# A change to a kernel

A Trainium2 kernel in Tile. Each change is traced through the code before it is run; then its result is given, and at the end why.

## The inputs

From the reference program:

~~~python
D_MODEL = 1024
BATCH = 1
SEQ = 1024
DEPTH = 1
MEM_LEN = 256
NORM_EPS = 1e-6
MASK_VALUE = -1e30
TINY = 1e-30
HG_HEADS = 4
HG_DK = 128
HG_DV = 128
HG_WIDTH = HG_HEADS * HG_DK
HG_VWIDTH = HG_HEADS * HG_DV
HG_CHUNK = 64
DA_HEADS = 4
DA_DK = 64
DA_DV = 2 * DA_DK
DA_WIDTH = DA_HEADS * 2 * DA_DK
DA_VWIDTH = DA_HEADS * DA_DV
Q_BLOCK = 128
ALIBI_MAX_BIAS = 8.0
RW_HEADS = 8
RW_HEAD = 64
RW_WIDTH = RW_HEADS * RW_HEAD
RW_DECAY_RANK = 64
RW_A_RANK = 64
RW_GATE_RANK = 128
RW_COLS = 3 * RW_WIDTH + RW_DECAY_RANK + RW_A_RANK + RW_GATE_RANK
RW_GN_EPS = 64e-5
RW_SPLITS = (RW_WIDTH, 2 * RW_WIDTH, 3 * RW_WIDTH, 3 * RW_WIDTH + RW_DECAY_RANK,
             3 * RW_WIDTH + RW_DECAY_RANK + RW_A_RANK)
N_BRANCH = 3
BRANCH_WIDTH = 512
OFF_HG_F = HG_WIDTH
OFF_HG_I = 2 * HG_WIDTH
OFF_HG_G = OFF_HG_I + HG_VWIDTH
OFF_DA_Q = OFF_HG_G + HG_VWIDTH
OFF_DA_K = OFF_DA_Q + DA_WIDTH
OFF_DA_V = OFF_DA_K + DA_WIDTH
OFF_RW = OFF_DA_V + DA_VWIDTH
XA_HEADS = 4
D_FF = 2816
~~~

The reference program's inputs, by name, type and shape:

~~~text
x: float32 [1, 1024, 1024]
mem: float32 [1, 256, 1024]
norm_mix_g: float32 [1, 1024]
w_in: float32 [1, 1024, 8448]
b_gate: float32 [1, 3072]
hgrn_lb_param: float32 [1, 512]
hgrn_norm_g: float32 [1, 512]
diff_lambda: float32 [1, 4, 64]
diff_subln_g: float32 [1, 128]
rwkv_mu: float32 [1, 1792]
rwkv_w0: float32 [1, 512]
rwkv_w_up: float32 [1, 64, 512]
rwkv_a0: float32 [1, 512]
rwkv_a_up: float32 [1, 64, 512]
rwkv_g_up: float32 [1, 128, 512]
rwkv_k_k: float32 [1, 512]
rwkv_k_a: float32 [1, 512]
rwkv_r_k: float32 [1, 8, 64]
rwkv_ln_g: float32 [1, 512]
rwkv_ln_b: float32 [1, 512]
w_branch: float32 [1, 3, 512, 1024]
w_out: float32 [1, 1024, 1024]
norm_xa_g: float32 [1, 1024]
norm_mem_g: float32 [1, 1024]
xa_wq: float32 [1, 1024, 1024]
xa_wkv: float32 [1, 1024, 2048]
xa_wo: float32 [1, 1024, 1024]
norm_ffn_g: float32 [1, 1024]
ffn_w_up: float32 [1, 1024, 5632]
ffn_conv_w: float32 [1, 3, 2816]
ffn_conv_b: float32 [1, 2816]
ffn_w_down: float32 [1, 2816, 1024]
final_norm_g: float32 [1024]
~~~

## The kernel

This version passes the check below. Parts that the changes do not touch are left out, as marked.

~~~python
import itertools
import math
from contextlib import ExitStack
import numpy as np
import concourse.bacc as _bacc
import concourse.bass as bass
import concourse.tile as tile
from concourse import mybir
from concourse.bass_utils import run_bass_kernel_spmd
F32 = mybir.dt.float32
F32R = mybir.dt.float32r
U8 = mybir.dt.uint8
BF16 = mybir.dt.bfloat16
AF = mybir.ActivationFunctionType
ALU = mybir.AluOpType
AX = mybir.AxisListType
PSUM = bass.MemoryType.PSUM
P = 128
S = 1024
DM = 1024
NK = 8
# ... lines 22 to 28 stand in the diff
    ("norm_mix_g", 8), ("norm_xa_g", 8), ("norm_mem_g", 8), ("norm_ffn_g", 8), ("b_gate", 24),
    ("hgrn_lb_param", 4), ("hgrn_norm_g", 4), ("diff_subln_g", 1), ("rwkv_mu", 14), ("rwkv_w0", 4),
    ("rwkv_a0", 4), ("rwkv_k_k", 4), ("rwkv_k_a", 4), ("rwkv_r_k", 4), ("rwkv_ln_g", 4), ("rwkv_ln_b", 4),
):
    PROWS[_name] = (_n, _cnt)
    _n += _cnt
NPROWS = _n
def shape_consts():
    f = np.float32
    c = {}
    c["c_ident"] = np.eye(128, dtype=f)
    i = np.arange(128)[:, None] % 64
    t = np.arange(64)[None, :]
    c["c_rwmask"] = np.concatenate([(i < t), (i <= t)], axis=1).astype(f)
    c["c_eye32"] = np.eye(32, dtype=f).reshape(1, 1024)
    head = (np.arange(128)[:, None] // 64 == np.arange(2)[None, :]).astype(f)
    c["c_ind"] = head
    c["c_blk"] = head @ head.T
# ... lines 47 to 59 left out
class K:
    def __init__(self, tc, I, ctx):
        self.tc, self.nc, self.I, self.ctx = tc, tc.nc, I, ctx
    def setup(self):
        nc, tc, I, ctx = self.nc, self.tc, self.I, self.ctx
# ... lines 65 to 72 left out
        with tc.tile_pool(name="rows", bufs=1) as rp:
# ... lines 74 to 90 left out
    def open_w(self, ctx, raw=2, hi=2, lo=2):
        self.wp = ctx.enter_context(self.tc.tile_pool(name="w", bufs=1))
        self.wb = (raw, hi, lo)
    def wsplit(self, src, nk, n, tag=""):
        nc, wp = self.nc, self.wp
        raw = wp.tile([P, nk, n], F32, tag="raw" + tag, name="raw", bufs=self.wb[0])
        nc.sync.dma_start(out=raw, in_=src.rearrange("(k p) n -> p k n", p=P))
        hi = wp.tile([P, nk, n], F32R, tag="whi" + tag, name="whi", bufs=self.wb[1])
        lo = wp.tile([P, nk, n], F32R, tag="wlo" + tag, name="wlo", bufs=self.wb[2])
        nc.scalar.copy(out=hi, in_=raw)
# ... lines 101 to 104 left out
    def job(self, src, evac, xhi, xlo, nk=NK):
        nc = self.nc
        hi, lo = self.wsplit(src, nk, P)
        ps = self.dps.tile([P, 1024], F32, tag="d", name="ps_d")
        for k in range(nk):
            for h in range(2):
                o = ps[:, 512 * h:512 * h + 512]
                nc.tensor.matmul(o, lhsT=hi[:, k, :], rhs=xhi(k, h), start=(k == 0), stop=False)
                yield
                nc.tensor.matmul(o, lhsT=hi[:, k, :], rhs=xlo(k, h), start=False, stop=False)
                yield
            for h in range(2):
# ... lines 117 to 120 left out
                yield
# ... lines 122 to 126 left out
    stream = iter(())
    fed = 0
    def feed(self, n, after):
        with self.tc.issue_after(after.ins):
            for _ in range(n):
                next(self.stream, None)
        self.fed += n
    def upto(self, n):
        while self.fed < n:
            next(self.stream, None)
            self.fed += 1
    def fill(self, n):
        for _ in range(n):
            next(self.stream, None)
        self.fed += n
    def drain(self):
        for _ in self.stream:
            pass
    def norm_tile(self, pool, xt, out, nm):
# ... lines 146 to 149 left out
        nc.gpsimd.tensor_scalar(out=ms, in0=ms, scalar1=1.0 / DM, scalar2=1e-6, op0=ALU.mult, op1=ALU.add)
# ... lines 151 to 163 left out
    def make_hT(self, pool):
# ... lines 165 to 168 left out
        with tc.tile_pool(name="xin", bufs=5) as xp:
            for h in range(2):
                xs = []
                for j in range(4):
                    i = 4 * h + j
                    xt = xp.tile([P, DM], F32, tag="xt", name="xt", bufs=4)
                    nc.sync.dma_start(out=xt, in_=self.I["x"][0, P * i:P * i + P, :])
                    xn = xp.tile([P, DM], F32, tag="xn", name="xn", bufs=6)
                    self.norm_tile(xp, xt, xn, "x")
                    xs.append(xn)
                self.transp_split(xs, "norm_mix_g", self.hT[0][h], self.hT[1][h], 4)
    def w_in(self, c0, n=P):
        return self.I["w_in"][0, :, c0:c0 + n]
    def rwkv(self, o_dram, gate_jobs):
        nc, tc, I = self.nc, self.tc, self.I
        V, A, G, T = nc.vector, nc.scalar, nc.gpsimd, nc.tensor
        with ExitStack() as ctx:
            sp = ctx.enter_context(tc.tile_pool(name="rws", bufs=1))
            bp = ctx.enter_context(tc.tile_pool(name="rwb", bufs=1))
            dp = ctx.enter_context(tc.tile_pool(name="rwd", bufs=2, space=bass.MemoryType.DRAM))
# ... lines 189 to 206 stand in the diff
            for o, n, a, b in ((omu, "rwkv_mu", -1.0, 1.0), (hw0, "rwkv_w0", 0.5, 0.0), (ha0, "rwkv_a0", 0.5, 0.0),
                               (nkk, "rwkv_k_k", -1.0, 0.0), (hkk, "rwkv_k_k", 0.5, 0.0),
                               (hka, "rwkv_k_a", 0.5, 0.0), (cka, "rwkv_k_a", -0.5, 1.0)):
                G.tensor_scalar(out=o, in0=self.pcs(n), scalar1=a, scalar2=b, op0=ALU.mult, op1=ALU.add)
            c2 = 0.5 * math.exp(-0.5)
            hv = (slice(0, 64), slice(64, 128))
            ch = lambda x: x.rearrange("p (c t) -> p c t", t=64)
            halves = (slice(0, 512), slice(512, 1024))
            def tl(tag, shape=None, bufs=1, dt=F32):
                return bp.tile(shape or [P, S], dt, tag=tag, name=tag, bufs=bufs)
            def zjob(c0, mi, out):
                def evac(ps):
                    t1 = tl("t1", [P, S + 1])
                    V.memset(t1[:, 0:1], 0.0)
                    A.activation(out=t1[:, 1:], in_=ps, func=AF.Identity, scale=self.pc("rwkv_mu", mi))
                    V.scalar_tensor_tensor(out=out(), in0=ps, scalar=omu[:, mi:mi + 1], in1=t1[:, 0:S], op0=ALU.mult, op1=ALU.add)
                yield from self.job(self.w_in(OFF_RW + c0), evac, self.hhi, self.hlo)
            def zshift(c0, mi, out):
                for _ in zjob(c0, mi, lambda: out):
                    pass
            def mm2(out, lhsT, rhs, start=True, stop=True):
                for e in range(2):
                    i = T.matmul(out[hv[e]], lhsT=lhsT[hv[e]], rhs=rhs[hv[e]], start=start, stop=stop, tile_position=(64 * e, 64 * e))
                return i
            def turn(src, evac, g0=0, g1=2, n=6):
                for g in range(g0, g1):
                    ps = self.mps.tile([P, 512], F32, tag="m", name="ps_turn")
                    for c in range(8):
                        i = mm2(ps[:, 64 * c:64 * c + 64], src[:, 8 * (g - g0) + c, :], idd)
                    self.feed(n, i)
                    evac(g, ps.rearrange("p (c t) -> p c t", t=64))
            wa_dram = dp.tile([2, 4, P, S], F32, name="wa_dram", bufs=1)
            g_dram = dp.tile([4, P, S], F32, name="g_dram", bufs=1)
            wu = tl("Vt", [P, 2, 512])
# ... lines 241 to 247 stand in the diff
                wuh, wul = wus[:, 0], wus[:, 1]
                A.copy(out=wuh, in_=wu)
                V.tensor_tensor(out=wul, in0=wu, in1=wuh.bitcast(F32), op=ALU.subtract)
                wdad = tl("Y")
                zshift(1536, 12, wdad)
                A.activation(out=wdad[0:64, :], in_=wdad[0:64, :], func=AF.Tanh)
                xs = tl("E", [P, 2, S], dt=F32R)
                for j, (a, b) in enumerate(((hv[0], hv[1]), (hv[1], hv[0]))):
                    A.copy(out=xs[a, j, :], in_=wdad[a, :])
                    V.tensor_tensor(out=xs[b, j, :], in0=wdad[a, :], in1=xs[a, j, :].bitcast(F32), op=ALU.subtract)
                yield
                for p in range(4):
                    for j, (a, bias) in enumerate(((hv[0], hw0), (hv[1], ha0))):
                        cs = slice(P * p, P * p + P)
                        for h, hs in enumerate(halves):
                            ps = self.mps.tile([P, 512], F32, tag="m", name="ps_up")
                            T.matmul(ps, lhsT=wuh[:, j, cs], rhs=xs[:, j, hs], start=True, stop=False)
                            i = T.matmul(ps, lhsT=wul[a, j, cs], rhs=xs[a, j, hs], start=False, stop=True)
# ... lines 266 to 269 left out
            def code_gates():
# ... lines 271 to 273 left out
                V.tensor_scalar(out=sgd, in0=sgd, scalar1=0.5, scalar2=0.5, op0=ALU.mult, op1=ALU.add)
                yield
                for p in range(4):
                    for h, hs in enumerate(halves):
                        ps = self.mps.tile([P, 512], F32, tag="m", name="ps_g")
                        i = T.matmul(ps, lhsT=gup[:, P * p:P * p + P], rhs=sgd[:, hs], start=True, stop=True)
                        self.feed(8, i)
                        g_ = tl(f"o{h + 1}", [P, 512])
                        A.copy(out=g_, in_=ps)
                        nc.sync.dma_start(out=g_dram[p, :, hs], in_=g_)
            Z = [{} for _ in range(4)]
            def zj(p, n):
                c0, mi = {"k": (512, 4), "r": (0, 0), "v": (1024, 8)}[n]
                def new():
                    Z[p][n] = tl(n)
                    return Z[p][n]
                yield from zjob(c0 + P * p, mi + p, new)
            def run(*jobs):
                for j in jobs:
                    for _ in j:
                        pass
            def pre_k(p):
                pp = slice(p, p + 1)
                W = Z[p]
                k_ = W["k"]
                thw, tha = tl("thw"), tl("tha")
# ... lines 300 to 306 stand in the diff
                gin = tl("gin")
                A.activation(out=gin, in_=thw, func=AF.Exp, scale=c2)
                gC = W["gC"] = tl("gC", [P, 16], bufs=2)
                V.tensor_copy(out=gC, in_=gam[:, :, 64])
                sq = tl("tmpa")
# ... lines 312 to 324 stand in the diff
                V.reciprocal(out=rinv, in_=rinv)
                A.activation(out=tha, in_=tha, func=AF.Identity, scale=hka[:, pp], bias=cka[:, pp])
                V.tensor_tensor(out=k_, in0=k_, in1=tha, op=ALU.mult)
                ma = mid_a(p, W)
                next(ma)
                V.tensor_tensor(out=Kt, in0=ch(k_), in1=ch(gin), op=ALU.mult)
                yield
                yield from ma
            def pre_rv(p):
                W = Z[p]
                k_, r_, v_, gam, AR = (W[n] for n in ("k", "r", "v", "gam", "AR"))
                V.tensor_tensor(out=AR[:, :, 1, :], in0=ch(r_), in1=gam[:, :, 1:65], op=ALU.mult)
                V.scalar_tensor_tensor(out=r_, in0=r_, scalar=self.pc("rwkv_r_k", p), in1=k_, op0=ALU.mult, op1=ALU.mult)
                bonus = W["bonus"] = dp.tile([P, S], F32, tag="bonus", name="bonus")
                bv = tl("t1")
                for hs in halves:
                    ps = self.mps.tile([P, 512], F32, tag="m", name="ps_b")
                    i = T.matmul(ps, lhsT=blk, rhs=r_[:, hs], start=True, stop=True)
# ... lines 343 to 345 left out
            def mid_a(p, W):
                AR, B, rinv = W["AR"], W["B"], W["rinv"]
                Ea = tl("Ea", [P, 16, 64])
                for g in range(2):
                    ps = self.mps.tile([P, 512], F32, tag="m", name="ps_pa")
                    for j in range(8):
                        i = mm2(ps[:, 64 * j:64 * j + 64], B[:, 8 * g + j, :], AR[:, 8 * g + j, 0, :])
                    self.feed(8, i)
                    for j in range(8):
                        c = 8 * g + j
                        V.scalar_tensor_tensor(out=Ea[:, c, :], in0=ps[:, 64 * j:64 * j + 64], scalar=rinv[:, c:c + 1],
                                               in1=mask[:, 0:64], op0=ALU.mult, op1=ALU.mult)
                scr = dp.tile([2, 2, 16, 32, 32], F32, tag="scr", name="scr")
                for e in range(2):
                    for b in range(2):
                        a = 64 * e + 32 * b
                        nc.sync.dma_start(out=scr[e, b].rearrange("c i t -> i c t"), in_=Ea[a:a + 32, :, 32 * b:32 * b + 32])
                D, Q, X = tl("thw", [64, 32, 32]), tl("tha", [64, 32, 32]), tl("tmpa", [64, 1024])
                nc.sync.dma_start(out=D, in_=scr.rearrange("e b c i t -> (e b c) i t"))
                nc.sync.dma_start(out=Q.rearrange("p i t -> p (i t)"), in_=I["c_eye32"].to_broadcast([64, 1024]))
                for i in range(31):
                    n, m = i + 1, 31 - i
                    x3 = X[:, 0:n * m].rearrange("p (a b) -> p a b", b=m)
                    V.tensor_tensor(out=x3, in0=Q[:, 0:n, i:i + 1].to_broadcast([64, n, m]),
                                    in1=D[:, i:i + 1, n:32].to_broadcast([64, n, m]), op=ALU.mult)
# ... lines 371 to 388 stand in the diff
                    A.copy(out=Td[a:a + 32], in_=ps3[a:a + 32])
                ps = self.mps.tile([P, 512], F32, tag="m", name="ps_m1")
                ps3 = ps.rearrange("p (c t) -> p c t", t=32)
                for c in range(16):
                    for a in (0, 64):
                        i = T.matmul(ps3[a + 32:a + 64, c, :], lhsT=Ea[a:a + 32, c, 32:64], rhs=Td[a:a + 32, c, :],
                                     start=True, stop=True, tile_position=(a, a + 32))
                self.feed(8, i)
                for a in (0, 64):
                    A.copy(out=M1[a + 32:a + 64], in_=ps3[a + 32:a + 64])
                ps = self.mps.tile([P, 512], F32, tag="m", name="ps_g1")
# ... lines 400 to 410 stand in the diff
                AR, B, Kt, rinv, v_ = W["AR"], W["B"], W["K"], W["rinv"], W["v"]
                Vt, Ktt = W["V"], W["Kt"] = tl("Vt", [P, 16, 64]), tl("Ktt", [P, 16, 64])
                E = W["E"] = tl("E", [P, 16, 320])
                turn(ch(v_), lambda g, ps: A.copy(out=Vt[:, 8 * g:8 * g + 8, :], in_=ps), n=0)
                yield
                turn(AR[:, :, 0, :], lambda g, ps: A.copy(out=E[:, 8 * g:8 * g + 8, 128:192], in_=ps))
                ARc = AR.rearrange("p c j t -> p c (j t)")
                for g in range(4):
                    ps = self.mps.tile([P, 512], F32, tag="m", name="ps_pk")
                    for j in range(4):
                        i = mm2(ps[:, P * j:P * j + P], Kt[:, 4 * g + j, :], ARc[:, 4 * g + j, :])
                    self.feed(6, i)
                    V.tensor_tensor(out=E[:, 4 * g:4 * g + 4, 192:320], in0=ps.rearrange("p (j t) -> p j t", t=128),
                                    in1=mask.unsqueeze(1).to_broadcast([P, 4, P]), op=ALU.mult)
                G.tensor_copy(out=AR[:, :, 0, :], in_=idd.unsqueeze(1).to_broadcast([P, 16, 64]))
                turn(B, lambda g, ps: V.tensor_tensor(out=E[:, 8 * g:8 * g + 8, 0:64], in0=ps,
                                                      in1=rinv[:, 8 * g:8 * g + 8].unsqueeze(2).to_broadcast([P, 8, 64]), op=ALU.mult))
                turn(Kt, lambda g, ps: A.copy(out=Ktt[:, 8 * g:8 * g + 8, :], in_=ps))
                for g in range(2):
                    ps = self.mps.tile([P, 512], F32, tag="m", name="ps_pr")
                    for j in range(8):
                        i = mm2(ps[:, 64 * j:64 * j + 64], B[:, 8 * g + j, :], AR[:, 8 * g + j, 1, :])
                    self.feed(6, i)
                    for j in range(8):
                        c = 8 * g + j
# ... lines 436 to 442 stand in the diff
                    for j in range(8):
                        i = mm2(ps[:, 64 * j:64 * j + 64], E[:, 8 * g + j, 192:256], Vt[:, 8 * g + j, :])
                    self.feed(6, i)
                    A.copy(out=E[:, 8 * g:8 * g + 8, 192:256], in_=ps.rearrange("p (c t) -> p c t", t=64))
                for g in range(4):
                    ps = self.mps.tile([P, 512], F32, tag="m", name="ps_TA")
                    for j in range(4):
                        i = mm2(ps[:, P * j:P * j + P], TT[:, 4 * g + j, :], E[:, 4 * g + j, 128:256])
                    self.feed(6, i)
                    A.copy(out=E[:, 4 * g:4 * g + 4, 128:256], in_=ps.rearrange("p (j t) -> p j t", t=128))
                for g in range(4):
                    ps = self.mps.tile([P, 512], F32, tag="m", name="ps_M")
                    for j in range(4):
                        i = mm2(ps[:, P * j:P * j + P], E[:, 4 * g + j, 128:192], E[:, 4 * g + j, 0:128])
                    self.feed(6, i)
                    V.tensor_tensor(out=ARc[:, 4 * g:4 * g + 4, :], in0=ps.rearrange("p (j t) -> p j t", t=128),
                                    in1=ARc[:, 4 * g:4 * g + 4, :], op=ALU.add)
            def chain(p, W):
                AR, E, Vt, Ktt, gC = (W[n] for n in ("AR", "E", "V", "Kt", "gC"))
                S_ = W["Y"] = tl("Y", [P, 16, 64])
                def outputs(g):
                    ps = self.mps.tile([P, 512], F32, tag="m", name="ps_Y")
                    for j in range(8):
                        c, o = 8 * g + j, ps[:, 64 * j:64 * j + 64]
                        mm2(o, E[:, c, 256:320], Vt[:, c, :], stop=False)
                        i = mm2(o, E[:, c, 64:128], E[:, c, 192:256], start=False, stop=(c == 0))
                        if c:
                            i = mm2(o, AR[:, c, 1, :], S_[:, c, :], start=False)
                    self.feed(6, i)
                    A.copy(out=S_[:, 8 * g:8 * g + 8, :], in_=ps.rearrange("p (c t) -> p c t", t=64))
                for c in range(15):
                    ps = cps.tile([P, 512], F32, tag="c", name="ps_c")[:, 0:64]
                    mm2(ps, Ktt[:, c, :], Vt[:, c, :], stop=False)
                    i = mm2(ps, E[:, c, 0:64], E[:, c, 192:256], start=False, stop=(c == 0))
                    if c:
                        i = mm2(ps, AR[:, c, 0, :], S_[:, c, :], start=False)
                    self.feed(2, i)
                    V.tensor_scalar(out=S_[:, c + 1, :], in0=ps, scalar1=gC[:, c:c + 1], scalar2=None, op0=ALU.mult)
                    if c == 8:
                        outputs(0)
                outputs(1)
            def out(p, W):
                for g in range(2):
                    Y = W["Y"][:, 8 * g:8 * g + 8, :]
                    hs = halves[g]
                    st, st2 = tl("gst", [P, 8]), tl("gst2", [P, 8])
                    V.tensor_reduce(out=st, in_=Y, op=ALU.add, axis=AX.X)
                    G.tensor_scalar(out=st, in0=st, scalar1=-1.0 / 64, scalar2=None, op0=ALU.mult)
                    V.tensor_tensor(out=Y, in0=Y, in1=st.unsqueeze(2).to_broadcast([P, 8, 64]), op=ALU.add)
                    yq = tl("o2", [P, 8, 64])
                    A.activation(out=yq, in_=Y, func=AF.Square)
                    V.tensor_reduce(out=st2, in_=yq, op=ALU.add, axis=AX.X)
                    G.tensor_scalar(out=st2, in0=st2, scalar1=1.0 / 64, scalar2=64e-5, op0=ALU.mult, op1=ALU.add)
# ... lines 496 to 498 left out
                    nc.sync.dma_start(out=bv, in_=W["bonus"][:, hs])
# ... lines 500 to 502 left out
                    G.tensor_tensor(out=o, in0=o, in1=bv, op=ALU.add)
                    g_ = tl("o1", [P, 512])
                    nc.sync.dma_start(out=g_, in_=g_dram[p, :, hs])
                    G.tensor_tensor(out=o, in0=o, in1=g_, op=ALU.mult)
                    nc.sync.dma_start(out=o_dram[p, :, hs], in_=o)
            ng = [0]
            def gates(n):
                js = range(ng[0], ng[0] + n)
                ng[0] += n
                return gate_jobs(js)
            cg, co = code_gates(), codes()
            next(co)
            run(zj(0, "k"))
            self.stream = itertools.chain(zj(0, "r"), zj(0, "v"))
            run(co)
            self.drain()
            self.stream = gates(GA)
            pk = pre_k(0)
            next(pk)
# ... lines 522 to 547 stand in the diff
                    run(pk)
            self.drain()
    def gate_jobs(self, pool, th_dram, js):
        nc = self.nc
        if not hasattr(self, "hb"):
            self.hb = self.cp.tile([P, 24], F32, name="hbgate")
            nc.gpsimd.tensor_scalar(out=self.hb, in0=self.pcs("b_gate"), scalar1=0.5, scalar2=None, op0=ALU.mult)
        for j in js:
            def evac(ps, j=j):
                th = pool.tile([P, S], F32, tag="th", name="th", bufs=1)
                nc.scalar.activation(out=th, in_=ps, func=AF.Tanh, scale=0.5, bias=self.hb[:, j:j + 1])
                nc.sync.dma_start(out=th_dram[j], in_=th)
            yield from self.job(self.w_in(OFF_GATE + P * j), evac, self.hhi, self.hlo)
    def gates(self, *a):
        for _ in self.gate_jobs(*a):
            pass
    def diff_setup(self, sp, tp):
        nc, I = self.nc, self.I
        V, A, G, T = nc.vector, nc.scalar, nc.gpsimd, nc.tensor
# ... lines 567 to 570 left out
        G.tensor_tensor(out=l2, in0=lam[:, 0::2, :], in1=lam[:, 1::2, :], op=ALU.mult)
        ls = tp.tile([P, 2], F32, name="ls")
        V.tensor_reduce(out=ls, in_=l2, op=ALU.add, axis=AX.X)
        A.activation(out=ls, in_=ls, func=AF.Exp)
        self.nlam = sp.tile([P, 1], F32, name="nlam")
        V.tensor_tensor(out=self.nlam, in0=ls[:, 1:2], in1=ls[:, 0:1], op=ALU.subtract)
        V.tensor_scalar(out=self.nlam, in0=self.nlam, scalar1=-0.2, scalar2=None, op0=ALU.add)
        self.subg = sp.tile([P, 1], F32, name="subg")
        G.tensor_scalar(out=self.subg, in0=self.pc("diff_subln_g"), scalar1=0.8, scalar2=None, op0=ALU.mult)
    def diff_head(self, bp, pps, h, o_dram):
        nc, I = self.nc, self.I
        V, A, G, T = nc.vector, nc.scalar, nc.gpsimd, nc.tensor
        def tl(tag, shape=None, bufs=1, dt=F32):
            return bp.tile(shape or [P, S], dt, tag=tag, name=tag, bufs=bufs)
# ... lines 585 to 587 left out
        A.activation(out=qT, in_=self.dense_m(self.w_in(OFF_DA + P * h), self.hhi, self.hlo), func=AF.Copy, scale=0.125)
        A.copy(out=kT, in_=self.dense_m(self.w_in(OFF_DA + 512 + P * h), self.hhi, self.hlo))
        A.copy(out=vT, in_=self.dense_m(self.w_in(OFF_DA + 1024 + P * h), self.hhi, self.hlo))
        Vt = tl("a_V", [P, 8, P], bufs=2)
        for g in range(2):
            ps = self.mps.tile([P, 512], F32, tag="m", name="ps_av")
            for j in range(4):
                T.transpose(ps[:, P * j:P * j + P], vT[:, P * (4 * g + j):P * (4 * g + j) + P], self.ident)
            A.copy(out=Vt[:, 4 * g:4 * g + 4, :], in_=ps.rearrange("p (j v) -> p j v", v=P))
        O = tl("a_O", [P, 8, P])
        for j in range(8):
# ... lines 599 to 601 left out
            for c in range(2):
                p_ = tl(f"a_p{c}", bufs=2 - c)
                for g, a in enumerate(range(0, n, 512)):
                    b = min(n, a + 512)
                    ps = pps.tile([P, 512], F32, tag="s", name="ps_s")
                    T.matmul(ps[:, 0:b - a], lhsT=qT[64 * c:64 * c + 64, P * j:P * j + P], rhs=kT[64 * c:64 * c + 64, a:b], start=True, stop=True)
                    V.tensor_tensor_reduce(out=p_[:, a:b], in0=ps[:, 0:b - a], in1=bias[:, 1024 - n + a:1024 - n + b], op0=ALU.add,
# ... lines 609 to 622 left out
            V.scalar_tensor_tensor(out=pr[0][:, 0:n], in0=pr[1][:, 0:n], scalar=cf, in1=pr[0][:, 0:n], op0=ALU.mult, op1=ALU.add)
            aT = tl("a_aT", [P, 8, P], 2)
            for g in range(0, j + 1, 4):
                m = min(4, j + 1 - g)
                ps = self.mps.tile([P, 512], F32, tag="m", name="ps_at")
                for i in range(m):
                    T.transpose(ps[:, P * i:P * i + P], pr[0][:, P * (g + i):P * (g + i) + P], self.ident)
                A.copy(out=aT[:, g:g + m, :], in_=ps[:, 0:P * m].rearrange("p (i q) -> p i q", q=P))
            ps = self.mps.tile([P, 512], F32, tag="m", name="ps_o")
            for i in range(j + 1):
                T.matmul(ps[:, 0:P], lhsT=aT[:, i, :], rhs=Vt[:, i, :], start=(i == 0), stop=(i == j))
            V.tensor_scalar(out=O[:, j, :], in0=ps[:, 0:P], scalar1=rz[:, 0:1], scalar2=None, op0=ALU.mult)
        sq = tl("a_vT")
        A.activation(out=sq, in_=O.rearrange("p j v -> p (j v)"), func=AF.Square)
        ss = tl("a_ss", [P, 8])
        V.tensor_reduce(out=ss, in_=sq.rearrange("p (j v) -> p j v", v=P), op=ALU.add, axis=AX.X)
        G.tensor_scalar(out=ss, in0=ss, scalar1=1.0 / P, scalar2=1e-6, op0=ALU.mult, op1=ALU.add)
        G.tensor_tensor(out=ss, in0=ss, in1=self.mhalf[:, 0:8], op=ALU.pow)
        G.tensor_tensor(out=O, in0=O, in1=ss.unsqueeze(2).to_broadcast([P, 8, P]), op=ALU.mult)
        o = tl("a_vT")
        for g in range(2):
            ps = self.mps.tile([P, 512], F32, tag="m", name="ps_ot")
            for j in range(4):
                T.transpose(ps[:, P * j:P * j + P], O[:, 4 * g + j, :], self.ident)
            A.activation(out=o[:, 512 * g:512 * g + 512], in_=ps, func=AF.Identity, scale=self.subg)
        nc.sync.dma_start(out=o_dram[h], in_=o)
    def hgrn_setup(self, sp, tp):
        nc, I = self.nc, self.I
        V, A, G, T = nc.vector, nc.scalar, nc.gpsimd, nc.tensor
        p_ = self.pcs("hgrn_lb_param")
        e = tp.tile([P, 4], F32, name="lb_e")
        G.tensor_tensor(out=e, in0=p_, in1=p_, op=ALU.subtract)
        A.activation(out=e, in_=e, func=AF.Exp)
        r = tp.tile([P, 4], F32, name="lb_r")
        V.reciprocal(out=r, in_=e)
        V.tensor_tensor(out=e, in0=e, in1=r, op=ALU.mult)
        self.lb = sp.tile([P, 4], F32, name="lb")
        V.tensor_tensor(out=self.lb, in0=e, in1=e, op=ALU.subtract)
        self.olb = sp.tile([P, 4], F32, name="olb")
        V.tensor_scalar(out=self.olb, in0=self.lb, scalar1=-1.0, scalar2=1.0, op0=ALU.mult, op1=ALU.add)
        self.hgn = sp.tile([P, 4], F32, name="hgn")
        G.tensor_scalar(out=self.hgn, in0=self.pcs("hgrn_norm_g"), scalar1=0.5, scalar2=None, op0=ALU.mult)
        self.reset128 = sp.tile([P, S], BF16, name="reset128")
        G.memset(self.reset128, 1.0)
        G.memset(self.reset128[:, 0::128], 0.0)
        self.lvl = sp.tile([P, 8, P], U8, name="lvl")
        lvf = tp.tile([P, 8, P], F32, name="lvf")
        nc.sync.dma_start(out=lvf, in_=I["c_lvl"])
        V.tensor_copy(out=self.lvl, in_=lvf)
    def hgrn_head(self, bp, pps, h, o_dram):
        nc, I = self.nc, self.I
        V, A, G, T = nc.vector, nc.scalar, nc.gpsimd, nc.tensor
        hh = slice(h, h + 1)
        def tl(tag, shape=None, bufs=1, dt=F32):
            return bp.tile(shape or [P, S], dt, tag=tag, name=tag, bufs=bufs)
        ps = self.dense_m(self.w_in(OFF_HG + 512 + P * h), self.hhi, self.hlo)
        x, e, L, b = tl("h_x"), tl("h_e"), tl("h_L"), tl("h_b")
        A.activation(out=x, in_=ps, func=AF.Copy, scale=-1.0)
        V.tensor_scalar(out=e, in0=x, scalar1=40.0, scalar2=None, op0=ALU.min)
        A.activation(out=e, in_=e, func=AF.Exp)
        A.activation(out=L, in_=e, func=AF.Ln, bias=1.0)
        A.activation(out=e, in_=e, func=AF.Ln, bias=1.0, scale=self.lb[:, hh])
        V.tensor_tensor(out=L, in0=L, in1=x, op=ALU.max)
        V.tensor_tensor(out=b, in0=e, in1=L, op=ALU.subtract)
        V.tensor_scalar(out=b, in0=b, scalar1=math.log(1e-30), scalar2=None, op0=ALU.max)
        V.tensor_tensor_scan(out=b, data0=self.reset128, data1=b, initial=0.0, op0=ALU.mult, op1=ALU.add)
        k_ = tl("h_k")
        V.tensor_tensor(out=k_, in0=x, in1=L, op=ALU.subtract)
        A.activation(out=k_, in_=k_, func=AF.Exp)
        V.tensor_scalar(out=k_, in0=k_, scalar1=self.olb[:, hh], scalar2=None, op0=ALU.mult)
        ps = self.dense_m(self.w_in(OFF_HG + P * h), self.hhi, self.hlo)
        q_ = tl("h_q")
        A.activation(out=q_, in_=ps, func=AF.Tanh, scale=0.5)
        V.scalar_tensor_tensor(out=q_, in0=q_, scalar=1.0, in1=ps, op0=ALU.add, op1=ALU.mult)
        vT = tl("h_x")
        A.copy(out=vT, in_=self.dense_m(self.w_in(OFF_HG + 1024 + P * h), self.hhi, self.hlo))
        Vt = tl("h_V", [P, 8, P])
        for g in range(2):
            ps = self.mps.tile([P, 512], F32, tag="m", name="ps_hv")
            for j in range(4):
                T.transpose(ps[:, P * j:P * j + P], vT[:, P * (4 * g + j):P * (4 * g + j) + P], self.ident)
            A.copy(out=Vt[:, 4 * g:4 * g + 4, :], in_=ps.rearrange("p (j v) -> p j v", v=P))
        b3 = b.rearrange("p (c t) -> p c t", t=P)
        qe, ke, el = tl("h_qe"), tl("h_ke"), tl("h_el", [P, 8])
        A.activation(out=qe, in_=b, func=AF.Exp)
        V.tensor_copy(out=el, in_=qe[:, 127::128])
        G.tensor_tensor(out=qe, in0=qe, in1=q_, op=ALU.mult)
        G.tensor_tensor(out=ke.rearrange("p (c t) -> p c t", t=P), in0=b3[:, :, 127:128].to_broadcast([P, 8, P]), in1=b3, op=ALU.subtract)
        A.activation(out=ke, in_=ke, func=AF.Exp)
        V.tensor_tensor(out=ke, in0=ke, in1=k_, op=ALU.mult)
        kt = tl("h_L", [P, 8, P])
        for g in range(2):
            ps = self.mps.tile([P, 512], F32, tag="m", name="ps_hk")
            for j in range(4):
                T.transpose(ps[:, P * j:P * j + P], ke[:, P * (4 * g + j):P * (4 * g + j) + P], self.ident)
            A.copy(out=kt[:, 4 * g:4 * g + 4, :], in_=ps.rearrange("p (j v) -> p j v", v=P))
        sc = tl("h_sc", [P, 8, P])
        G.memset(sc, 0.0)
        for li, hl in enumerate((64, 32, 16, 8, 4, 2, 1, 0)):
# ... lines 722 to 737 left out
            for g in range(2):
                ps = pps.tile([P, 512], F32, tag="s", name="ps_l")
                for j in range(4):
                    t0 = P * (4 * g + j)
                    T.matmul(ps[:, P * j:P * j + P], lhsT=ml[:, t0:t0 + P], rhs=mr[:, t0:t0 + P], start=True, stop=True)
# ... lines 743 to 746 left out
        for g in range(2):
            po = self.mps.tile([P, 512], F32, tag="m", name="ps_ho")
            for j in range(4):
                c = 4 * g + j
                q = po[:, P * j:P * j + P]
                T.matmul(q, lhsT=sc[:, c, :], rhs=Vt[:, c, :], start=True, stop=(c == 0))
                if c:
                    T.matmul(q, lhsT=qe[:, P * c:P * c + P], rhs=St, start=False, stop=True)
                if c < 7:
                    ps = self.mps.tile([P, 512], F32, tag="m", name="ps_hs")
                    T.matmul(ps[:, 0:P], lhsT=kt[:, c, :], rhs=Vt[:, c, :], start=True, stop=True)
# ... lines 758 to 760 left out
                    else:
                        V.scalar_tensor_tensor(out=Sn, in0=St, scalar=el[:, c:c + 1], in1=ps[:, 0:P], op0=ALU.mult, op1=ALU.add)
                    St = Sn
            A.activation(out=O[:, 4 * g:4 * g + 4, :], in_=po.rearrange("p (j t) -> p j t", t=P), func=AF.Copy, scale=0.5)
        sq = tl("h_e")
        A.activation(out=sq, in_=O.rearrange("p j v -> p (j v)"), func=AF.Square)
        ss = tl("h_ss", [P, 8])
        V.tensor_reduce(out=ss, in_=sq.rearrange("p (j v) -> p j v", v=P), op=ALU.add, axis=AX.X)
        G.tensor_scalar(out=ss, in0=ss, scalar1=1.0 / P, scalar2=1e-6, op0=ALU.mult, op1=ALU.add)
        G.tensor_tensor(out=ss, in0=ss, in1=self.mhalf[:, 0:8], op=ALU.pow)
        G.tensor_tensor(out=O, in0=O, in1=ss.unsqueeze(2).to_broadcast([P, 8, P]), op=ALU.mult)
        ps = self.dense_m(self.w_in(OFF_HG + 1536 + P * h), self.hhi, self.hlo)
        sg = tl("h_ke")
        A.activation(out=sg, in_=ps, func=AF.Tanh, scale=0.5)
        V.scalar_tensor_tensor(out=sg, in0=sg, scalar=1.0, in1=ps, op0=ALU.add, op1=ALU.mult)
        o = tl("h_L")
        for g in range(2):
            ps = self.mps.tile([P, 512], F32, tag="m", name="ps_ht")
            for j in range(4):
                T.transpose(ps[:, P * j:P * j + P], O[:, 4 * g + j, :], self.ident)
            gs = slice(512 * g, 512 * g + 512)
            V.scalar_tensor_tensor(out=o[:, gs], in0=ps, scalar=self.hgn[:, hh], in1=sg[:, gs], op0=ALU.mult, op1=ALU.mult)
        nc.sync.dma_start(out=o_dram[h], in_=o)
    def attn_mixers(self, o_da, o_hg, fill):
        tc = self.tc
        with ExitStack() as ctx:
            sp = ctx.enter_context(tc.tile_pool(name="mxs", bufs=1))
            with tc.tile_pool(name="mxt", bufs=1) as tp:
                self.diff_setup(sp, tp)
                self.hgrn_setup(sp, tp)
# ... lines 791 to 793 left out
            for h in range(4):
                self.diff_head(ap, pps, h, o_da)
                self.hgrn_head(hp, pps, h, o_hg)
                fill(h)
    def memory(self, qk_dram, vo_dram):
        nc, tc, I = self.nc, self.tc, self.I
        V, A, G, T = nc.vector, nc.scalar, nc.gpsimd, nc.tensor
        with ExitStack() as ctx:
            sp = ctx.enter_context(tc.tile_pool(name="mem", bufs=1))
            bp = ctx.enter_context(tc.tile_pool(name="memb", bufs=2))
            mT = [sp.tile([P, NK, 256], F32R, name=f"mT{n}") for n in ("hi", "lo")]
# ... lines 805 to 812 left out
            kv = [sp.tile([P, 16, 256], F32R, name=f"kv{n}") for n in ("hi", "lo")]
            for m in range(16):
# ... lines 815 to 817 left out
                for k in range(NK):
                    T.matmul(o, lhsT=hi[:, k, :], rhs=mT[0][:, k, :], start=(k == 0), stop=False)
                    T.matmul(o, lhsT=hi[:, k, :], rhs=mT[1][:, k, :], start=False, stop=False)
                    T.matmul(o, lhsT=lo[:, k, :], rhs=mT[0][:, k, :], start=False, stop=(k == NK - 1))
                A.copy(out=kv[0][:, m, :], in_=o)
                V.tensor_tensor(out=kv[1][:, m, :], in0=o, in1=kv[0][:, m, :].bitcast(F32), op=ALU.subtract)
            for h in range(4):
                wt = [[None, None], [None, None]]
                for d in range(2):
# ... lines 827 to 831 left out
                    for g in range(2):
                        ps = self.mps.tile([P, 512], F32, tag="m", name="ps_wq")
                        for j in range(4):
                            T.transpose(ps[:, P * j:P * j + P], raw[:, 4 * g + j, :], self.ident)
                        gs = slice(512 * g, 512 * g + 512)
                        A.copy(out=wt[0][d][:, gs], in_=ps)
                        V.tensor_tensor(out=wt[1][d][:, gs], in0=ps, in1=wt[0][d][:, gs].bitcast(F32), op=ALU.subtract)
                qk = bp.tile([P, NK, 256], F32, tag="qk", name="qk", bufs=1)
                for k in range(NK):
# ... lines 841 to 843 left out
                    for d in range(2):
                        for a, b in ((0, 0), (0, 1), (1, 0)):
                            T.matmul(o, lhsT=wt[a][d][:, P * k:P * k + P], rhs=kv[b][:, 2 * h + d, :], start=(n == 0), stop=(n == 5))
# ... lines 847 to 849 left out
            for h in range(4):
                wo = [self.wsplit(I["xa_wo"][0, 256 * h + P * d:256 * h + P * d + P, :], 1, DM) for d in range(2)]
                for t in range(2):
                    vo = bp.tile([P, DM], F32, tag="vo", name="vo")
                    ps = self.dps.tile([P, 1024], F32, tag="d", name="ps_vo")
                    for g in range(2):
                        gs = slice(512 * g, 512 * g + 512)
                        n = 0
                        for d in range(2):
                            for a, b in ((0, 0), (0, 1), (1, 0)):
                                T.matmul(ps[:, gs], lhsT=kv[a][:, 8 + 2 * h + d, P * t:P * t + P], rhs=wo[d][b][:, 0, gs],
                                         start=(n == 0), stop=(n == 5))
                                n += 1
                    A.copy(out=vo, in_=ps)
                    nc.sync.dma_start(out=vo_dram[256 * h + P * t:256 * h + P * t + P, :], in_=vo)
    def tokmajor(self, src, xt, evac, split=False):
        nc = self.nc
        for h, q in [(h, q) for h in range(2) for q in range(4)] if split else [(None, q) for q in range(4)]:
# ... lines 868 to 870 left out
            for i in range(8) if h is None else range(4 * h, 4 * h + 4):
                ps = self.tps.tile([P, 512], F32, tag="t", name="ps_tm")
                o = ps[:, 0:256]
                ts = slice(P * (i % 4), P * (i % 4) + P)
# ... lines 875 to 885 left out
    def norm_g(self, pool, xt, g, out):
# ... lines 887 to 890 left out
        nc.gpsimd.tensor_scalar(out=ms, in0=ms, scalar1=1.0 / DM, scalar2=1e-6, op0=ALU.mult, op1=ALU.add)
        nc.gpsimd.tensor_tensor(out=rs, in0=ms, in1=self.mhalf[:, :1], op=ALU.pow)
        nc.vector.scalar_tensor_tensor(out=out, in0=xt, scalar=rs, in1=g, op0=ALU.mult, op1=ALU.mult)
    def to_T(self, xn, T2, i):
        nc = self.nc
        ts = slice(P * (i % 4), P * (i % 4) + P)
        for g in range(2):
# ... lines 898 to 902 left out
            nc.scalar.copy(out=hi, in_=p3)
# ... lines 904 to 906 left out
    def merge(self, o_dram, th_dram):
        nc, tc, I = self.nc, self.tc, self.I
        V, A, G, T = nc.vector, nc.scalar, nc.gpsimd, nc.tensor
        with ExitStack() as ctx:
            bp = ctx.enter_context(tc.tile_pool(name="mg", bufs=1))
            acc = bp.tile([P, NK, S], F32, name="acc")
            mT = None
            for bi, n in enumerate((2, 1, 0)):
                ohi, olo = (self.actp.tile([P, 4, S], F32R, tag="act", name=t) for t in ("ohi", "olo"))
                if bi == 2:
                    mT = self.halves("mT")
                for k in range(4):
                    raw = bp.tile([P, S], F32, tag="oraw", name="oraw", bufs=2)
                    nc.sync.dma_start(out=raw, in_=o_dram[n, k])
                    A.copy(out=ohi[:, k, :], in_=raw)
                    V.tensor_tensor(out=olo[:, k, :], in0=raw, in1=ohi[:, k, :].bitcast(F32), op=ALU.subtract)
                for m in range(NK):
                    th = bp.tile([P, S], F32, tag="mth", name="mth", bufs=2)
# ... lines 925 to 927 left out
                    if bi == 0:
                        V.scalar_tensor_tensor(out=acc[:, m, :], in0=th, scalar=1.0, in1=ps, op0=ALU.add, op1=ALU.mult)
                        continue
                    V.scalar_tensor_tensor(out=th, in0=th, scalar=1.0, in1=ps, op0=ALU.add, op1=ALU.mult)
                    G.tensor_tensor(out=acc[:, m, :], in0=acc[:, m, :], in1=th, op=ALU.add)
# ... lines 933 to 939 left out
    def trunk(self, mT, qk_dram, vo_dram, xr, bp):
        nc, tc, I = self.nc, self.tc, self.I
        V, A, G, T = nc.vector, nc.scalar, nc.gpsimd, nc.tensor
        def resid(nm, g, T2):
            def f(q, i, o):
                xs = xr[:, i, 256 * q:256 * q + 256]
                V.tensor_tensor(out=xs, in0=o, in1=xs, op=ALU.add)
# ... lines 947 to 955 left out
        def soft(q, i, o):
# ... lines 957 to 964 left out
            for j in range(2):
                T.transpose(ps[:, P * j:P * j + P], p_[:, P * j:P * j + P], self.ident)
            p3 = ps[:, 0:256].rearrange("p (k t) -> p k t", t=P)
            ts = slice(P * (i % 4), P * (i % 4) + P)
            hi, lo = (pT[a][i // 4][:, 2 * q:2 * q + 2, ts] for a in range(2))
            A.copy(out=hi, in_=p3)
# ... lines 971 to 976 left out
    def ffn(self, h3, xr, out):
        nc, tc, I = self.nc, self.tc, self.I
        V, A, G, T = nc.vector, nc.scalar, nc.gpsimd, nc.tensor
        with ExitStack() as ctx:
            sp = ctx.enter_context(tc.tile_pool(name="ffs", bufs=1))
            bp = ctx.enter_context(tc.tile_pool(name="ff", bufs=2))
            hhi, hlo = (lambda k, h: h3[0][h][:, k, :]), (lambda k, h: h3[1][h][:, k, :])
            rows = sp.tile([88, P], F32, name="ffrows")
            nc.sync.dma_start(out=rows[0:66, :], in_=I["ffn_conv_w"].rearrange("l w (r p) -> (l w r) p", p=P))
            nc.sync.dma_start(out=rows[66:88, :], in_=I["ffn_conv_b"].rearrange("l (r p) -> (l r) p", p=P))
            cw = sp.tile([P, 88], F32, name="cw")
            ps = self.mps.tile([P, 512], F32, tag="m", name="ps_cw")
            T.transpose(ps[:, 0:88], rows, self.ident[0:88, 0:88])
            V.tensor_copy(out=cw, in_=ps[:, 0:88])
            g4 = self.gain(sp, I["final_norm_g"].unsqueeze(0))
            col = lambda j, f: cw[:, NFF * j + f:NFF * j + f + 1]
            NG = 2
            for g0 in range(0, NFF, NG):
                acts, wd = [], []
                at = self.actp.tile([P, NG, 2, S], F32R, tag="act", name="ffact")
                for f in range(g0, g0 + NG):
                    pu = self.dense_m(I["ffn_w_up"][0, :, P * f:P * f + P], hhi, hlo)
                    u = bp.tile([P, S + 2], F32, tag="u", name="u", bufs=1)
                    G.memset(u[:, 0:2], 0.0)
                    A.copy(out=u[:, 2:], in_=pu)
                    y = bp.tile([P, S], F32, tag="y", name="y", bufs=2)
                    A.activation(out=y, in_=pu, func=AF.Identity, scale=col(2, f), bias=col(3, f))
                    V.scalar_tensor_tensor(out=y, in0=u[:, 1:S + 1], scalar=col(1, f), in1=y, op0=ALU.mult, op1=ALU.add)
                    V.scalar_tensor_tensor(out=y, in0=u[:, 0:S], scalar=col(0, f), in1=y, op0=ALU.mult, op1=ALU.add)
# ... lines 1006 to 1009 left out
                    A.copy(out=hi, in_=y)
# ... lines 1011 to 1016 left out
                    A.copy(out=wh, in_=raw)
                    G.tensor_tensor(out=wl, in0=raw, in1=wh.bitcast(F32), op=ALU.subtract)
                    wd.append((wh, wl))
                for i in range(8):
                    ts = slice(P * i, P * i + P)
                    for c in range(2):
                        cs = slice(512 * c, 512 * c + 512)
                        ps = self.tps.tile([P, 512], F32, tag="t", name="ps_dn")
                        n = 0
                        for f in range(NG):
                            for a, b in ((0, 0), (0, 1), (1, 0)):
                                T.matmul(ps, lhsT=acts[f][a][:, ts], rhs=wd[f][b][:, cs], start=(n == 0), stop=(n == 3 * NG - 1))
                                n += 1
                        V.tensor_tensor(out=xr[:, i, cs], in0=ps, in1=xr[:, i, cs], op=ALU.add)
                    if g0 + NG == NFF:
                        y = bp.tile([P, S], F32, tag="y", name="fin", bufs=2)
                        self.norm_g(bp, xr[:, i, :], g4, y)
                        nc.sync.dma_start(out=out[0, ts, :], in_=y)
def program(tc, I, O, ctx):
    nc = tc.nc
    b = K(tc, I, ctx)
    b.setup()
    dr = ctx.enter_context(tc.tile_pool(name="dram", bufs=1, space=bass.MemoryType.DRAM))
    o_dram = dr.tile([3, 4, P, S], F32, name="o_dram")
    th = dr.tile([24, P, S], F32, name="th_dram")
    qk = dr.tile([DM, DM], F32, name="qk_dram")
    vo = dr.tile([DM, DM], F32, name="vo_dram")
    with ExitStack() as cw:
        b.open_w(cw)
        with ExitStack() as c1:
# ... lines 1047 to 1051 left out
            b.attn_mixers(o_dram[1], o_dram[0], lambda p: b.gates(gp, th, range(19 + p, 20 + p if p < 3 else 24)))
# ... lines 1053 to 1069 left out
def build(shapes):
    nc = _bacc.Bacc("TRN2", target_bir_lowering=False, num_devices=1)
    I = {n: nc.dram_tensor(n, list(s), mybir.dt.from_np(d), kind="ExternalInput").ap() for n, s, d in shapes}
    O = {"out": nc.dram_tensor("out_0_dram", [1, S, DM], F32, kind="ExternalOutput").ap()}
# ... lines 1074 to 1085 left out
~~~

## The check

Each version is built for the chip and then run in the instruction-level simulator with its race detector on. The run must end, and the outputs must be finite and agree with the reference within bounds. A version can fail by a data race, a semaphore race, a deadlock, NaN or inf, wrong values, a read of memory that it has not written, or a refusal by the build. The simulator fills memory that was never written with NaN and refuses most reads of bytes that still belong to an earlier tile. Tile gives a tile its slot at its first write; tiles of one tag take their slots in the order in which the code first writes them, while other ready work may be reordered; a deadlock over slots is found when the kernel is built.

## Change 1, to the kernel above

~~~diff
--- before.py
+++ after.py
@@ -22,7 +22,7 @@
 OFF_HG, OFF_DA, OFF_RW, OFF_GATE, N_IN = 0, 2048, 3584, 5376, 8448
 D_FF = 2816
 NFF = 22
-GA, GB, GC, F0, FA, FK = 6, 3, 4, 96, 48, 48
+GA, GK, GB, GC, F0, FA, FK = 6, 1, 2, 4, 96, 48, 48
 PROWS = {}
 _n = 0
 for _name, _cnt in (
@@ -189,18 +189,15 @@
             cps = ctx.enter_context(tc.tile_pool(name="rwc", bufs=2, space=PSUM))
             mask = sp.tile([P, P], F32, name="rwmask")
             nc.sync.dma_start(out=mask, in_=I["c_rwmask"])
-            reset = sp.tile([P, S], BF16, name="reset64")
-            G.memset(reset, 1.0)
-            G.memset(reset[:, 0::64], 0.0)
-            ones = sp.tile([P, 1], F32, name="ones")
+            ones = sp.tile([P, 64], F32, name="ones")
             G.memset(ones, 1.0)
             blk = sp.tile([P, P], F32, name="blk")
             nc.sync.dma_start(out=blk, in_=I["c_blk"])
             idd = sp.tile([P, 64], F32, name="idd")
             V.tensor_copy(out=idd[0:64, :], in_=self.ident[0:64, 0:64])
             V.tensor_copy(out=idd[64:128, :], in_=self.ident[64:128, 64:128])
-            Qd = sp.tile([P, 16, 64], F32, name="Qd")
-            G.memset(Qd, 0.0)
+            TT = sp.tile([P, 16, 64], F32, name="TT")
+            G.memset(TT, 0.0)
             d = sp.tile([P, 38], F32, name="rwpar")
             omu, hw0, ha0, nkk, hkk, hka, cka = (d[:, a:b] for a, b in
                                                  ((0, 14), (14, 18), (18, 22), (22, 26), (26, 30), (30, 34), (34, 38)))
@@ -241,7 +238,7 @@
             for h in range(2):
                 nc.sync.dma_start(out=wu[hv[h], 0, :], in_=I["rwkv_w_up"][0])
                 nc.sync.dma_start(out=wu[hv[h], 1, :], in_=I["rwkv_a_up"][0])
-            gup = tl("TT", [P, 512])
+            gup = tl("gin", [P, 512])
             nc.sync.dma_start(out=gup, in_=I["rwkv_g_up"][0])
             def codes():
                 wus = tl("AR", [P, 2, 2, 512], bufs=2, dt=F32R)
@@ -300,7 +297,9 @@
                 nc.sync.dma_start(out=thw, in_=wa_dram[0, p])
                 nc.sync.dma_start(out=tha, in_=wa_dram[1, p])
                 G.tensor_scalar(out=thw, in0=thw, scalar1=1.0, scalar2=None, op0=ALU.add)
-                V.tensor_tensor_scan(out=thw, data0=reset, data1=thw, initial=0.0, op0=ALU.mult, op1=ALU.add)
+                for c in range(16):
+                    cs = slice(64 * c, 64 * c + 64)
+                    V.tensor_tensor_scan(out=thw[:, cs], data0=ones, data1=thw[:, cs], initial=0.0, op0=ALU.mult, op1=ALU.add)
                 gam = W["gam"] = tl("gam", [P, 16, 65])
                 G.memset(gam[:, :, 0:1], 1.0)
                 A.activation(out=gam[:, :, 1:65], in_=ch(thw), func=AF.Exp, scale=-c2)
@@ -312,13 +311,13 @@
                 A.activation(out=sq, in_=k_, func=AF.Square, scale=self.pc("rwkv_k_k", p))
                 AR = W["AR"] = tl("AR", [P, 16, 2, 64], bufs=2)
                 V.scalar_tensor_tensor(out=AR[:, :, 0, :], in0=ch(k_), scalar=nkk[:, pp], in1=gam[:, :, 0:64], op0=ALU.mult, op1=ALU.mult)
-                B, Kt = W["B"], W["K"] = tl("B", [P, 16, 64]), tl("Kt", [P, 16, 64])
+                B, Kt = W["B"], W["K"] = tl("B", [P, 16, 64], bufs=2), tl("Kt", [P, 16, 64], bufs=2)
                 V.scalar_tensor_tensor(out=B, in0=ch(k_), scalar=hkk[:, pp], in1=ch(gin), op0=ALU.mult, op1=ALU.mult)
                 V.scalar_tensor_tensor(out=B, in0=ch(tha), scalar=1.0, in1=B, op0=ALU.add, op1=ALU.mult)
                 self.fill(FK)
                 ps = self.mps.tile([P, 512], F32, tag="m", name="ps_ss")
                 for c in range(16):
-                    i = mm2(ps[:, c:c + 1], sq[:, 64 * c:64 * c + 64], ones)
+                    i = mm2(ps[:, c:c + 1], sq[:, 64 * c:64 * c + 64], ones[:, 0:1])
                 self.feed(8, i)
                 rinv = W["rinv"] = tl("rinv", [P, 16], bufs=2)
                 V.tensor_scalar(out=rinv, in0=ps[:, 0:16], scalar1=1e-24, scalar2=None, op0=ALU.max)
@@ -371,18 +370,18 @@
                     V.tensor_tensor(out=Q[:, 0:n, n:32], in0=Q[:, 0:n, n:32], in1=x3, op=ALU.add)
                 scr2 = dp.tile([2, 2, 16, 32, 32], F32, tag="scr2", name="scr2")
                 nc.sync.dma_start(out=scr2.rearrange("e b c i t -> (e b c) i t"), in_=Q)
+                yield
                 for e in range(2):
                     for b in range(2):
                         a = 64 * e + 32 * b
-                        nc.sync.dma_start(out=Qd[a:a + 32, :, 32 * b:32 * b + 32], in_=scr2[e, b].rearrange("c i t -> i c t"))
-                yield
+                        nc.sync.dma_start(out=TT[a:a + 32, :, 32 * b:32 * b + 32], in_=scr2[e, b].rearrange("c i t -> i c t"))
                 TM = tl("tmpa", [P, 2, 16, 32])
                 Td, M1 = TM[:, 0], TM[:, 1]
                 ps = self.mps.tile([P, 512], F32, tag="m", name="ps_td")
                 ps3 = ps.rearrange("p (c t) -> p c t", t=32)
                 for c in range(16):
                     for a in (0, 64):
-                        i = T.matmul(ps3[a:a + 32, c, :], lhsT=Qd[a:a + 32, c, 0:32], rhs=idd[a:a + 32, 0:32], start=True, stop=True,
+                        i = T.matmul(ps3[a:a + 32, c, :], lhsT=TT[a:a + 32, c, 0:32], rhs=idd[a:a + 32, 0:32], start=True, stop=True,
                                      tile_position=(a, a))
                 self.feed(8, i)
                 for a in (0, 64):
@@ -400,11 +399,9 @@
                 ps3 = ps.rearrange("p (c t) -> p c t", t=32)
                 for c in range(16):
                     for a in (0, 64):
-                        i = T.matmul(ps3[a:a + 32, c, :], lhsT=M1[a + 32:a + 64, c, :], rhs=Qd[a + 32:a + 64, c, 32:64],
+                        i = T.matmul(ps3[a:a + 32, c, :], lhsT=M1[a + 32:a + 64, c, :], rhs=TT[a + 32:a + 64, c, 32:64],
                                      start=True, stop=True, tile_position=(a + 32, a))
                 self.feed(8, i)
-                TT = W["TT"] = tl("TT", [P, 16, 64])
-                A.copy(out=TT, in_=Qd)
                 for a in (0, 64):
                     A.copy(out=TT[a:a + 32, :, 32:64], in_=ps3[a:a + 32])
             def mid_b(p, W):
@@ -436,7 +433,7 @@
                         V.scalar_tensor_tensor(out=E[:, c, 64:128], in0=ps[:, 64 * j:64 * j + 64], scalar=rinv[:, c:c + 1],
                                                in1=mask[:, 64:128], op0=ALU.mult, op1=ALU.mult)
             def mid_c(p, W):
-                AR, E, TT, Vt = (W[n] for n in ("AR", "E", "TT", "V"))
+                AR, E, Vt = (W[n] for n in ("AR", "E", "V"))
                 ARc = AR.rearrange("p c j t -> p c (j t)")
                 for g in range(2):
                     ps = self.mps.tile([P, 512], F32, tag="m", name="ps_R")
@@ -522,26 +519,31 @@
             run(cg)
             self.fill(F0)
             pre_rv(0)
+            self.stream = itertools.chain(zj(1, "k"), self.stream)
+            self.fill(48)
             run(pk)
             for p in range(4):
                 W = Z[p]
-                self.drain()
                 mb = mid_b(p, W)
                 next(mb)
                 if p < 3:
-                    self.stream = itertools.chain(zj(p + 1, "k"), zj(p + 1, "r"), zj(p + 1, "v"), gates(GB))
+                    self.drain()
+                    pk = pre_k(p + 1)
+                    self.stream = gates(GK)
+                    next(pk)
+                    self.drain()
+                    self.stream = itertools.chain(zj(p + 1, "r"), zj(p + 1, "v"), gates(GB))
                     self.fed = 0
                 else:
-                    self.stream = gates(GC)
+                    self.stream = itertools.chain(self.stream, gates(GC))
                 run(mb)
                 mid_c(p, W)
-                if p < 3:
-                    self.upto(144)
-                    pk = pre_k(p + 1)
-                    next(pk)
                 chain(p, W)
                 if p < 3:
+                    self.upto(96)
                     pre_rv(p + 1)
+                    if p < 2:
+                        self.stream = itertools.chain(zj(p + 2, "k"), self.stream)
                 out(p, W)
                 if p < 3:
                     self.fill(FA)
~~~

### Trace

1. Diff, in order.
 - Constants: adds GK=1, GB goes 3→2, other values are kept.
 - `reset` (BF16, 2048 B) is removed, `ones` becomes [P,64], and `Qd` is replaced by a persistent `TT` in `sp`, memset to 0.
 - `gup` moves from tag "TT" to tag "gin" (bufs 1).
 - The one 1024-long scan becomes 16 scans of 64.
 - B and Kt get bufs=2, and the ones-matmul takes `ones[:, 0:1]`.
 - `yield` in mid_a moves before the DMAs into TT. Both matmuls read TT, and the Qd→TT copy is dropped.
 - mid_c takes TT from the closure.
 - Driver: zj(1,"k") is chained in early, next(pk) for p+1 moves before run(mb), `upto(144)` becomes `upto(96)`, and k of p+2 is prepended after pre_rv(p+1).

2. Gate counts. Before: 6 + 3·3 + 4 = 19. After: 6 + 3·1 + 3·2 + 4 = 19. The attention part starts at `range(19 + p, ...)`, so every gate 0..23 is made once. `gates(n)` moves `ng[0]` eagerly at the call, so chaining does not repeat indices.

3. Scans. Old: data0 is 0 at columns 0, 64, ..., so the running sum restarts there. New: c=0 covers 0:64, c=7 covers 448:512, c=15 covers 960:1024, each with initial 0.0 and multiplier 1. The values are the same. `ones` is [P,64] and so is the slice. Operands are fp32 in SBUF, all starting at partition 0. In place, same elements, as before. `ones[:, 0:1]` is [P,1], and `rhs[hv[e]]` gives 64 rows by 1, as before.

4. Does TT hold stale data where Qd held zeros? Diagonal blocks are rewritten by four DMAs per p. The block [a:a+32, :, 32:64] is overwritten by `A.copy(out=TT[a:a+32, :, 32:64], in_=ps3[a:a+32])` each p. The block [a+32:a+64, :, 0:32] is touched by nobody after the memset and stays 0. The matmuls inside mid_a read only `TT[a:a+32, c, 0:32]` and `TT[a+32:a+64, c, 32:64]`, both diagonal blocks. The second operand of the last matmul is read before the copy, into a different column/partition block. Values hold.

5. Is TT(p) overwritten before mid_c(p) reads it? pre_k(p+1) now runs before run(mb) and mid_c(p), but `next(ma)` stops at the moved `yield`, just after scr2 is written. The TT DMAs come in `run(pk)`, after out(p). mid_c(p) is earlier in the code, and the dependency tracking turns that into a wait. This closes on the moved yield.

6. Tags crossing the earlier next(pk), trip p=0. B, Kt, AR, rinv and gC have two slots each: p=0 holds one and p=1 takes the other. gam(0) and k(0) are last read in pre_rv(0). v(0) is last read in next(mb), through `turn(ch(v_), ...)`. r(1) and v(1) are evacuated later, during mb/mid_c. Ea(0) is last read in the tail of mid_a(0), already run. thw, tha and tmpa of p=1 are written after the tail of mid_a(0) used TM. No later read goes back to an old slot there.

7. Is the feed count enough for pre_rv(1)? With fed=0: mid_b gives 12+24+12+12+12 = 72. mid_c gives 12 (if its left-out R group is like the others) + 12 + 24 + 24, less whichever group is not fed, so at least 60. chain gives 30+12 = 42. The sum is at least 174. A job is 8·6 = 48 yields, so r and v end soon after 96. Both exist before pre_rv(1). The middle trip p=1 has the same counts; at p=3 no new job is needed.

8. zj(1,"k") goes in front of a gate stream that may be in mid-accumulation. The gate job then keeps one "d" tile and one hi/lo pair while the k job takes others. open_w gives 2 of raw, hi and lo. The bufs of dps are left out; with two slots this works. It stays open.

9. Now `gup`. It is filled at the start by `nc.sync.dma_start(out=gup, in_=I["rwkv_g_up"][0])`, which takes the only slot of tag "gin". Who reads it last? code_gates: `T.matmul(ps, lhsT=gup[:, P * p:P * p + P], rhs=sgd[:, hs], ...)`, for p=0..3 and two halves. When is that traced? The driver reads:
 `cg, co = code_gates(), codes()`, `next(co)`, `run(zj(0, "k"))`, the stream, `run(co)`, `self.drain()`, `self.stream = gates(GA)`, `pk = pre_k(0)`, `next(pk)`, and only then `run(cg)`.
 Nothing printed advances cg before run(cg).

10. What does next(pk) write? pre_k(0) has no yield before `gin = tl("gin")` and `A.activation(out=gin, in_=thw, func=AF.Exp, scale=c2)`. Its first yield comes after Kt. So gin(0) has its first write in the code before all eight gup matmuls. Tag "gin" has bufs=1, so gin(0) gets its slot only when gup is released, and the release waits on all of gup's accessors, those in run(cg) included. Under the old tag "TT" the next tile was made in the tail of mid_a, inside run(pk), after run(cg).

11. Could the scheduler pull the gup matmuls ahead and free the slot? They write `self.mps.tile(..., tag="m", name="ps_g")`. Tiles of tag "m" are first written in code order. Between them and gin stand ps_ss (pre_k, needs only sq and ones) and the two ps_pa tiles of mid_a. ps_pa is written by `mm2(..., B[:, 8 * g + j, :], AR[...])`. B comes from `V.scalar_tensor_tensor(out=B, in0=ch(k_), scalar=hkk[:, pp], in1=ch(gin), ...)`. So:
 gin's slot ← release of gup ← ps_g matmuls ← ps_pa first written ← B ← gin.
 This is a cycle, whatever the number of mps slots, because the first-write order alone closes it. The left-out lines 271 to 273 (sgd) cannot break it, as they sit in the same late generator.

12. Space. B and Kt add 8192 B. Removing tag "TT" gives back 4096 B, reset gives 2048 B, and ones costs about 252 B more. Growth is about 2.3 KB. The total cannot be formed, since pools and tags of left-out lines (sgd, o, bv, constants) are missing. A refusal for space stays possible but is not shown.

13. Weighing. The values of TT, the scans, the gate counts and the doubled buffers hold. The gin/gup cycle is certain on every schedule: a single slot is held by a tile whose last readers are coded behind, and depend on, the next tile of that tag. The forecast is a deadlock over slots, met when the kernel is built. Second, far behind, is a lack of SBUF space.

Verdict before the run: it deadlocks (chance of passing: 4 in 100).

### Result

The version deadlocked.

~~~text
DeadlockException: Deadlock detected!
Tile tha_2089 (needed by I-2092, InstDMACopy from kernel.py::364) is waiting for a slot of tag 'tha' (without tag= or offset=, a tile's tag is its name) of pool 'rwb' (bufs=1); all of that tag's slots are held by tha_1868.
Tile gin_1891 (needed by I-1892, InstActivation from kernel.py::307) is waiting for a slot of tag 'gin' (without tag= or offset=, a tile's tag is its name) of pool 'rwb' (bufs=1); all of that tag's slots are held by gin_1520.
Tile gam_4080 (needed by I-4081, InstMemset from kernel.py::304) is waiting for a slot of tag 'gam' (without tag= or offset=, a tile's tag is its name) of pool 'rwb' (bufs=1); all of that tag's slots are held by gam_2760.
Tile whi_2347 (needed by I-2349, InstTensorCopy from kernel.py::100) is waiting for a slot of tag 'whi' (without tag= or offset=, a tile's tag is its name) of pool 'w' (bufs=2); all of that tag's slots are held by whi_1998, whi_2266.
Tile raw_2470 (needed by I-2471, InstDMACopy from kernel.py::97) is waiting for a slot of tag 'raw' (without tag= or offset=, a tile's tag is its name) of pool 'w' (bufs=2); all of that tag's slots are held by raw_2345, raw_2403.
If the tiles on a line above must be live at the same time, raise bufs= for their tag or give some of them another tag.
  line 1085, in kernel: nc = build([(n, a.shape, a.dtype) for n, a in ins.items()])
  line 1076, in build: with tile.TileContext(nc, schedule_with_timeline_sim=True) as tc:
~~~

## Trying a fix

Steps 9 to 11 found it: gin_1891 at line 307 waits for the slot held by gin_1520, which is `gup`. The waits on tha and gam follow from it, and those on whi and raw likely do. The weights need bytes free until `run(cg)` ends, which the persistent `TT` offers.

~~~diff
--- before.py
+++ after.py
@@ -198,5 +198,4 @@
             V.tensor_copy(out=idd[64:128, :], in_=self.ident[64:128, 64:128])
             TT = sp.tile([P, 16, 64], F32, name="TT")
-            G.memset(TT, 0.0)
             d = sp.tile([P, 38], F32, name="rwpar")
             omu, hw0, ha0, nkk, hkk, hka, cka = (d[:, a:b] for a, b in
@@ -239,5 +238,5 @@
                 nc.sync.dma_start(out=wu[hv[h], 0, :], in_=I["rwkv_w_up"][0])
                 nc.sync.dma_start(out=wu[hv[h], 1, :], in_=I["rwkv_a_up"][0])
-            gup = tl("gin", [P, 512])
+            gup = TT.rearrange("p c t -> p (c t)")[:, 0:512]
             nc.sync.dma_start(out=gup, in_=I["rwkv_g_up"][0])
             def codes():
@@ -518,4 +517,5 @@
             next(pk)
             run(cg)
+            G.memset(TT, 0.0)
             self.fill(F0)
             pre_rv(0)
~~~

Tag "gin" now belongs to `pre_k` alone. The memset follows the eight `gup` reads, and `TT` is first needed in `run(pk)`, so zeros still precede the four DMAs. No bytes are added. What remains is the unprinted number of "d" slots when the k job is put before an open gate job, and the growth of about 2.3 KB that the change brought. A pass is likely. Chance of passing: 80 in 100.

The patched version passed the check.

The run confirms that `TT` can hold the gate weights until `run(cg)` ends and that no second fault shows in the check; the patched version was not run on a chip. It cures the fault and keeps the change apart from the place of `gup`. It gives up the early zeroing: the memset, and with it the four DMAs into `TT` for p=0, now wait for the eight matmuls that read `gup`. No other printed place needs mending.

## Why change 1 failed

The rule comes from the stated check: a tile takes its slot at its first write, and tiles of one tag are first written in code order, so the holder of a tag's only slot must not have a reader that depends on the next tile of that tag. Before the change `gup` was protected by tag "TT", whose next tile was made in the tail of `mid_a`, traced in `run(pk)` after `run(cg)`.

On a chip. The build stops while the instructions are being ordered, so no program exists and nothing reaches a chip.

The trace in hindsight. The forecast of a deadlock was right, by the right cause. Steps 9 to 11 decided it.

Step 7 is false in its `mid_c` sum, "12 + 12 + 24 + 24": the code feeds 12 in the `ps_R` loop, 24 for `ps_TA` and 24 for `ps_M`, 60 in all, and the `ps_R` feed is printed, not left out. Its "at least 60" and "at least 174" stand, as 72 + 60 + 42 = 174.

Steps 8 and 12 left doubts about the hidden bufs of `dps` and the SBUF total. The patched version keeps the chained k job, the two slots of B and Kt and the growth of about 2.3 KB, and it passes, so both fit.

To carry over. When a tile moves to another tag with one slot, find its readers in traced generator order and the next tile of that tag. If the next tile is first written before any of these readers, check whether such a reader also depends on it, including through the first-write order of a PSUM tag.
